# A change to a kernel

A Trainium2 kernel in raw Bass. Each change is traced through the code before it is run; then its result is given, and at the end why.

## The inputs

From the reference program:

~~~python
D_MODEL = 1024
BATCH = 1
SEQ = 512
DEPTH = 2
D_MIX = D_MODEL
D_LRU = D_MIX // 2
H_LRU = 8
LRU_BLK = D_LRU // H_LRU
CONV_W = 4
LRU_C = 8.0
D_NSA = D_MIX - D_LRU
HEAD_DIM = 64
N_HEADS = D_NSA // HEAD_DIM
N_KV = 2
GROUP = N_HEADS // N_KV
KV_W = N_KV * HEAD_DIM
CMP_LEN = 32
CMP_STRIDE = 16
CMP_HID = 256
SLC_BLK = 64
SLC_TOPK = 16
WINDOW = 512
WIN_QBLK = 128
SLC_QBLK = 64
ROPE_THETA = 10000.0
EPS = 1e-6
NEG = -1e30
FORCE_BONUS = 1e4
SCALE = HEAD_DIM ** -0.5
D_IN = 2 * D_LRU + 2 * D_NSA + 6 * KV_W + 3 * N_HEADS
kernel_name = 'hymba_griffin_nsa_hybrid'
F32 = jnp.float32
_drawn_inputs = setup_inputs
def setup_inputs(seed: int = 0) -> dict:
    key = jax.random.key(seed)
    ks = jax.random.split(key, 20)
    nrm = lambda k, shape, scale: jax.random.normal(k, shape, dtype=F32) * scale
    u = jax.random.uniform(ks[7], (DEPTH, D_LRU), dtype=F32, minval=0.9, maxval=0.999)
    a0 = u ** (1.0 / LRU_C)
    return {
        'x': nrm(ks[0], (BATCH, SEQ, D_MODEL), 1.0),
        'norm_g': 1.0 + nrm(ks[1], (DEPTH, D_MODEL), 0.02),
        'w_in': nrm(ks[2], (DEPTH, D_MODEL, D_IN), D_MODEL ** -0.5),
        'conv_w': nrm(ks[3], (DEPTH, CONV_W, D_LRU), CONV_W ** -0.5),
        'conv_b': nrm(ks[4], (DEPTH, D_LRU), 0.02),
        'lru_wa': nrm(ks[5], (DEPTH, H_LRU, LRU_BLK, LRU_BLK), LRU_BLK ** -0.5),
        'lru_ba': nrm(ks[6], (DEPTH, D_LRU), 0.02),
        'lru_wi': nrm(ks[8], (DEPTH, H_LRU, LRU_BLK, LRU_BLK), LRU_BLK ** -0.5),
        'lru_bi': nrm(ks[9], (DEPTH, D_LRU), 0.02),
        'lru_lambda': jnp.log(a0) - jnp.log1p(-a0),
        'cmp_pos_k': nrm(ks[10], (DEPTH, CMP_LEN, HEAD_DIM), 0.1),
        'cmp_pos_v': nrm(ks[11], (DEPTH, CMP_LEN, HEAD_DIM), 0.1),
        'cmp_k_w1': nrm(ks[12], (DEPTH, CMP_LEN * HEAD_DIM, CMP_HID), (CMP_LEN * HEAD_DIM) ** -0.5),
        'cmp_k_w2': nrm(ks[13], (DEPTH, CMP_HID, HEAD_DIM), CMP_HID ** -0.5),
        'cmp_v_w1': nrm(ks[14], (DEPTH, CMP_LEN * HEAD_DIM, CMP_HID), (CMP_LEN * HEAD_DIM) ** -0.5),
        'cmp_v_w2': nrm(ks[15], (DEPTH, CMP_HID, HEAD_DIM), CMP_HID ** -0.5),
        'w_out': nrm(ks[16], (DEPTH, D_MIX, D_MODEL), D_MIX ** -0.5),
        'final_g': 1.0 + nrm(ks[17], (D_MODEL,), 0.02),
    }
def setup_inputs(seed=0):
    import zlib
    import numpy as np
    out = dict(_drawn_inputs(seed))
    spreads = {}
    factors = {'norm_g': 4.944,
     'lru_ba': 8.0,
     'lru_bi': 8.0,
     'cmp_pos_k': 8.0,
     'cmp_pos_v': 3.366,
     'final_g': 2.875}
    for name, (base, spread) in spreads.items():
        noise = np.random.default_rng([zlib.crc32(name.encode()), seed]).standard_normal(out[name].shape)
        drawn = base * np.exp(spread * noise) if base else spread * noise
        out[name] = __import__('jax').numpy.asarray(drawn.astype(out[name].dtype))
    for name, factor in factors.items():
        out[name] = (out[name] * factor).astype(out[name].dtype)
    return out
~~~

## The kernel

This version passes the check below. Parts that the changes do not touch are left out, as marked.

~~~python
from contextlib import ExitStack
import numpy as np
import concourse.bass as bass
from concourse import mybir
F32, F32R, BF16 = mybir.dt.float32, mybir.dt.float32r, mybir.dt.bfloat16
ALU, ACT, AX = mybir.AluOpType, mybir.ActivationFunctionType, mybir.AxisListType
P = 128
D_MODEL, SEQ, DEPTH = 1024, 512, 2
D_LRU = D_NSA = 512
LRU_BLK, CONV_W = 64, 4
HD, N_KV, GROUP = 64, 2, 4
CMP_LEN, CMP_STRIDE, CMP_HID = 32, 16, 256
EPS, BIG = 1e-6, 1e30
KT = D_MODEL // P
TT = SEQ // P
CT = D_LRU // P
NC = SEQ // CMP_STRIDE - CMP_LEN // CMP_STRIDE + 1
NPAIR = CMP_LEN // 2
NBLK = N_KV * NC
NCOL = NBLK + 2
HT = CMP_HID // P
COL_U, COL_GL, COL_Q, COL_GN = 0, 512, 1024, 1536
COL_KC, COL_VC, COL_KS, COL_VS, COL_KW, COL_VW, COL_GATE = 2048, 2176, 2304, 2432, 2560, 2688, 2816
N_GATE, GATE_COLS = 24, 32
PG, PFG, PCW, PCB, PBA, PBI, PLAM, NPAR = 0, 16, 24, 56, 64, 72, 80, 88
N_STAGE, N_RING, N_SLOT, N_E, N_SWP = 4, 3, 4, 6, 2
N_PAIR_COL = 2 * P
N_START = KT
PIECES = ((8, 8) + (4,) * 8 + (2, 0), (8, 8, 8) + (4,) * 9)
COEFS_AT = {1: ((0, 0), (0, 1)), 3: ((1, 0), (1, 1)), 5: ((2, 0),), 7: ((2, 1),), 9: ((3, 0),), 11: ((3, 1),)}
GATED_AT = {6: 0, 8: 1, 10: 2}
X_ON_ACT, N_WARM, N_IDLE = (1, 2, 4, 6), 10, 6
HALF = KT * P // 2
FIRST, SECOND, LAST = "kc", "vc", "vw"
GROUPS = [(0, 0), (0, 1), (0, 2), (1, 2), (1, 0), (1, 1), (2, 0), (2, 2), (2, 1), (3, 2), (3, 0), (3, 1)]
def group_order(i):
    return [group for group in GROUPS if group[0] == i]
def group_end(key):
    if key[0] == "C":
        return (key[1], 2) if key[2] == 1 else None
    return key[1:3] if key[3:] == (1, key[1]) else None
def probs_before(i, b, pair):
    if i == 0:
        return []
    if i == 1 or (i, b) == (2, 0):
        return [(i - 1, 0, pair), (i - 1, 1, pair)]
    return [(i, 0, pair)] if b else [(i - 1, 1, pair)]
def score_steps():
    steps = []
    for i in range(TT):
        heads = [(pair, r) for pair in range(2) for r in range(2)]
        if i < 2:
            n = 2 - i
            steps += [(i, (0, 1), tuple(heads[at:at + n])) for at in range(0, 4, n)]
        else:
            steps += [(i, (b,), (head,)) for b in range(2) for head in heads]
    return steps
def parts(step):
    return [(b, *head) for head in step[2] for b in step[1]]
def exp_parts(step, n):
    if len(step[1]) == 1:
        return [(0, n)]
    return [(at, g) for at, part in enumerate(parts(step)) if part[0] == n for g in range(N_KV)]
def tile_sets():
    def unit(i, b, pair):
        return [("P", i, b, pair, k) for k in (i, *range(i))]
    sets = [[*unit(0, 0, 0), *unit(0, 1, 0), *unit(0, 0, 1), *unit(0, 1, 1)], [("C", 0), ("C", 1)]]
    sets += [[*unit(1, 1, pair), *unit(1, 0, pair)] for pair in range(2)]
    sets += [[*unit(2, b, pair), *[("C", 2 + b)] * pair] for b in range(2) for pair in range(2)]
    return sets + [unit(3, b, pair) for b in range(2) for pair in range(2)]
SETS = tile_sets()
FAR = {tiles[0] for tiles in SETS[2:-1]}
UNIT_SET = {key[1:4]: n for n, tiles in enumerate(SETS) for key in tiles if key[0] == "P"}
def attention(l):
    pieces = [("F", ("Z", l, f"gn{r}"), p) for r in range(4) for p in range(KT)]
# ... lines 76 to 79 left out
    s, taken, closing, splits, tanhs, silus, finals = [], 0, [], 0, [], [], []
    def add(*some):
        s.extend((st[0], l, *st[1:]) for st in some)
    def fill(n):
        nonlocal taken, splits
        for st in pieces[taken:taken + n]:
            s.append(st)
            if st[0] == "G":
                if st[4] == CT - 1:
                    closing.append(("GE", *st[2:4]))
            elif st[2] == KT - 1 and st[1][0] == "Z":
                closing.append(("FE", st[1][2]))
                splits += 1
            elif st[1][0] == "OL" and st[2] % CT == CT - 1:
                closing.append(("OLE", 2 * st[1][2] + st[2] // CT))
                splits += st[2] == KT - 1
                splits += st[1:] == (("OL", DEPTH - 1, KT // 2 - 1), KT - 1)
        taken += n
    def close():
        for st in closing:
            add(st)
            if st[0] == "FE":
                tanhs.append(("TANH", st[1]))
                silus.append(("SG", st[1]))
            if st[0] == "GE" and st[2] == 1:
                add(("FMEAN", st[1]))
                finals.append(("FSCALE", st[1]))
        closing.clear()
    def split(kind):
        for _ in range(splits):
            add((kind,))
    def exps(step, half):
        return ("EX", step, half)
    def ended(n):
        last = {}
        for at, tiles in enumerate(SETS):
            for key in tiles:
                last[(key[1], 2) if key[0] == "C" else key[1:3]] = at + 1
        return [group for group in GROUPS if last[group] == n]
    fill(2)
    add(("TURN", LAST), ("TURNE", LAST))
    fill(N_START - 2)
    close()
    split("HI")
    add(*tanhs, ("CS2",), *silus)
    split("LO")
    splits = 0
    tanhs, silus, late = [], [], None
    for n, tiles in enumerate(SETS, 1):
        before = PIECES[l][n - 1]
        turns = [("T", key) for key in tiles if key not in FAR]
        gaps = max(1, len(turns) - 1)
        share = [before * (gaps - at) // gaps - before * (gaps - at - 1) // gaps for at in range(gaps)] + [0]
        for at, turn in enumerate(turns):
            add(turn)
            if at == 0:
                if late:
                    add(late)
                if n == len(SETS) - 1:
                    add(*(("K", *group) for group in COEFS_AT[n]), *(("KR", *group) for group in COEFS_AT[n]))
                add(*(("O", *group) for group in ended(n - 1)))
                if n == 1:
                    add(*(("K", *group) for group in COEFS_AT[n]), *(("KR", *group) for group in COEFS_AT[n]))
            if at == min(1, len(turns) - 1):
                add(*tanhs)
                if n < len(SETS) and SETS[n][0] in FAR:
                    add(("D", SETS[n][0]))
                if 1 < n < len(SETS) - 1:
                    add(*(("K", *group) for group in COEFS_AT.get(n, ())), *(("KR", *group) for group in COEFS_AT.get(n, ())))
                add(*silus)
                tanhs, silus = [], []
                if n in GATED_AT:
                    add(("Y", GATED_AT[n]), ("YH", "n", GATED_AT[n]))
            fill(share[at])
        split("HI")
        lows, splits = splits, 0
        if n in GATED_AT:
            add(("YL", "n", GATED_AT[n]))
        late = None
        if steps:
            a, b = steps.pop(0), steps.pop(0)
            add(("S", a), ("MX", a, 0), ("MX", a, 1))
            close()
            add(("S", b), ("MX", b, 0), ("MX", b, 1), exps(a, 0), exps(a, 1), exps(b, 0))
            late = exps(b, 1)
        else:
            close()
        add(*(("W", key) for key in tiles))
        if n < len(SETS) and SETS[n][0] in FAR:
            add(("DX", SETS[n][0]))
        add(*(("LO",) for _ in range(lows)))
    i = TT - 1
    add(*(("O", *group) for group in ended(len(SETS))), ("Y", i), ("YH", "n", i), ("YL", "n", i))
    while taken < len(pieces):
        fill(CT if taken % CT == 0 else CT - taken % CT)
        split("HI")
        lows, splits = splits, 0
        close()
        add(*(("LO",) for _ in range(lows)))
        if len(finals) > 1:
            add(finals.pop(0))
    add(*finals)
    return s
def schedule():
    s = []
    for l in range(DEPTH):
        def z(name, early=()):
            if early:
                s.extend([("ZP", l, name, 0, KT // 2), *((st[0], l, *st[1:]) for st in early), ("ZP", l, name, KT // 2, KT)])
            else:
                s.append(("ZP", l, name, 0, KT))
            s.extend([("Z", l, name), ("HI", l)])
        def c1(kv, *parts):
            s.extend(("C1", l, kv, part) for part in parts)
        def add(*steps):
            s.extend((st[0], l, *st[1:]) for st in steps)
# ... lines 196 to 259 left out
def stem(name):
    return name.rstrip("0123")
def ends_chunk(st):
    return st[0] in ("Z", "ON") or (st[0] == "F" and st[2] == KT - 1)
def chunk_of(st):
    return st[1] if st[0] == "F" else st
class Plan:
    def __init__(self, sched):
        self.split = []
# ... lines 269 to 284 left out
            elif k == "S" and st[2] == score_steps()[1]:
# ... lines 286 to 312 left out
        for at, st in enumerate(sched):
# ... lines 314 to 339 left out
        self.exps, self.exps_of, count = [], {}, 0
# ... lines 341 to 350 left out
        self.turn_no = {key: n for n, key in enumerate(self.turns)}
        self.turn_bank, self.bank_turns = [], []
        for key in self.turns:
            place = [tiles.index(key[1:]) - (tiles[0] in FAR) for tiles in SETS[-2:] if key[1:] in tiles]
            self.turn_bank.append(place[0] if place else 0)
            earlier = [n for n, bank in enumerate(self.turn_bank[:-1]) if bank == self.turn_bank[-1]]
            self.bank_turns.append(earlier[-1] if earlier else -1)
        self.near_no = dict(self.turn_no)
        self.far = [(st[1], *st[2]) for st in sched if st[0] == "D"]
        self.far_no = {key: n for n, key in enumerate(self.far)}
        self.weighed = [(st[1], *st[2]) for st in sched if st[0] == "W"]
        self.weigh_no = {key: n for n, key in enumerate(self.weighed)}
        places = {tile: n for tiles in SETS for n, tile in enumerate(tiles)}
        self.place = [places[key[1:]] for key in self.weighed]
        self.group_span = {}
        for n, key in enumerate(self.weighed):
            group = (key[0], key[2], 2) if key[1] == "C" else (key[0], *key[2:4])
            self.group_span[group] = (self.group_span.get(group, (n,))[0], n)
        self.groups = [st[1:] for st in sched if st[0] == "O"]
        self.group_no = {key: n for n, key in enumerate(self.groups)}
        self.coefs = [st[1:] for st in sched if st[0] == "K"]
        self.coef_no = {key: n for n, key in enumerate(self.coefs)}
        self.silus = {key: n for n, key in enumerate(st[1:] for st in sched if st[0] == "SG")}
        self.staged_at, count = {}, [0] * N_STAGE
        for n, key in enumerate(self.loads):
            count[n % N_STAGE] += 16 * self.pieces(key)
            self.staged_at[key] = count[n % N_STAGE]
    @staticmethod
    def pieces(key):
        if key[0] in ("ON", "OT"):
            return 2
        return 2 if key[0] == "Z" and stem(key[2]) in ("q", "gn") else 1
    @staticmethod
    def z_keys(key):
        return [key] if key[0] == "Z" else [(key[0], key[1], 2 * key[2] + mm) for mm in range(2)]
    @staticmethod
    def use(uses, key, who, banks, bank=None):
        def last(bank):
            return max((n for n, u in enumerate(uses) if u[2] == bank), default=-1)
        if bank is None:
            bank = min(range(banks), key=last)
        uses.append((key, who, bank, last(bank)))
    def freed(self, uses, n):
        who = uses[n][1]
        return who, sum(u[1] == who for u in uses[:n + 1])
def hybrid_trunk(nc, x, norm_g, w_in, conv_w, conv_b, lru_wa, lru_ba, lru_wi, lru_bi, lru_lambda,
# ... lines 397 to 404 left out
    with ctx:
        def sb(name, shape, dt=F32):
            return ctx.enter_context(nc.sbuf_tensor(name, shape, dt))
        def sem(name):
            return ctx.enter_context(nc.semaphore(name))
        def psum(name, n):
            return [ctx.enter_context(nc.psum_tensor(f"{name}{k}", [P, SEQ], F32)) for k in range(n)]
# ... lines 412 to 425 left out
        E = sb("E", [P, N_E, SEQ])
        swp = sb("swp", [P, N_SWP, SEQ])
# ... lines 428 to 434 left out
        hb, hid = sb("hb", [P, HT, NCOL]), sb("hid", [P, HT, NBLK])
# ... lines 436 to 442 left out
        soft = sb("soft", [P, 5, 8])
        nsp, psp = sb("nsp", [P, 8]), sb("psp", [P, 8])
        hba, hbi = sb("hba", [P, 8]), sb("hbi", [P, 8])
        ms, mhalf, rt = sb("ms", [P, TT]), sb("mhalf", [P, TT]), sb("rt", [P, TT])
        x_sq, table = sb("x_sq", [P, TT]), sb("table", [P, 1])
        par_row, pos_row = E[:, 0, 0:P], E[:, 0, P:2 * P]
        flat = cmpb[:, :].rearrange("p (j c) -> p j c", c=NCOL)
        sc = cmpb[:, 0:TT * 8 * NC].rearrange("p (i h c) -> p i h c", i=TT, c=NC)
        fin_sq, fin_ms, fin_rt = sb("fin_sq", [P, TT, 2]), sb("fin_ms", [P, TT]), sb("fin_rt", [P, TT])
        x_tok = probs[:, :, :].rearrange("p (t a) n -> p t (a n)", t=TT)
        dump = [E[:, 2:4, :], E[:, 4:6, :], silu_g[:, 0:2, :], silu_g[:, 2:4, :]]
        sq_tmp, sq_acc, spread_c = swp[:, 0, :], upad[:, CONV_W - 1:], [upad[:, CONV_W - 1:], probsT[:, N_SLOT, :]]
        coef_t, coef_rows = sb("coef_t", [P, 2, 32]), nc.dram_tensor("coef_rows", (2, 32, P), F32).ap()
        diag = probs[:, 0, :]
        UC, A = [probs[:, 0, :], probs[:, 1, :]], [probs[:, 2, :], probs[:, 3, :]]
        M, IU = [probs[:, 4, :], probs[:, 5, :]], [probs[:, 6, :], probs[:, 7, :]]
        THR, THI, TH, SQ = (probsT[:, n, :] for n in range(4))
        yn_hi, yn_lo = q_st[:, 0:GROUP, :], q_st[:, GROUP:2 * GROUP, :]
        z_ps, s_ps, t_ps = psum("z_ps", 2), psum("s_ps", 2), psum("t_ps", 2)
        (o_ps,), (a_ps,) = psum("o_ps", 1), psum("a_ps", 1)
        x_banks = [*t_ps, *s_ps, o_ps]
        o_banks, z_banks, aux_banks = [o_ps, a_ps], [*z_ps, o_ps], [a_ps, s_ps[1]]
        score_banks, turn_banks = [s_ps, [z_ps[1], t_ps[1]]], [t_ps[0], *s_ps, t_ps[1]]
        x_in = [sem(f"x_in{c}") for c in range(TT)]
        norm_in, par_in, tab_in, small_in = sem("norm_in"), sem("par_in"), sem("tab_in"), sem("small_in")
# ... lines 468 to 478 left out
        consts, lam_ok, exp_lam, lru_par = sem("consts"), sem("lam_ok"), sem("exp_lam"), sem("lru_par")
        x_new, h_hi_ok, h_lo_ok = sem("x_new"), sem("h_hi_ok"), sem("h_lo_ok")
        squared, sq_added, root_ok, diag_ok = sem("squared"), sem("sq_added"), sem("root_ok"), sem("diag_ok")
        gate_tanh, silu_ok = sem("gate_tanh"), sem("silu_ok")
        conv_ok, a_ok, th_ok, sq_ok, m_ok, root_m = sem("conv_ok"), sem("a_ok"), sem("th_ok"), sem("sq_ok"), sem("m_ok"), sem("root_m")
        ylru_ok, ylru_hi, ylru_lo = sem("ylru_ok"), sem("ylru_hi"), sem("ylru_lo")
        flat_ok, flat_act, hid_in, hid_tanh, hid_ok = sem("flat_ok"), sem("flat_act"), sem("hid_in"), sem("hid_tanh"), sem("hid_ok")
        rot_ok, rope_hi, rope_lo, swapped = sem("rot_ok"), sem("rope_hi"), sem("rope_lo"), [sem(f"swapped{k}") for k in range(N_SWP)]
        cs_sub, cs_exp, cs_ok = sem("cs_sub"), sem("cs_exp"), sem("cs_ok")
        min_ok, exp_ok, coef_ok, o_done = sem("min_ok"), sem("exp_ok"), sem("coef_ok"), sem("o_done")
        coef_out, spread_in = [sem(f"coef_out{k}") for k in range(2)], [sem(f"spread_in{k}") for k in range(2)]
        pt_act, pv_done = sem("pt_act"), sem("pv_done")
        blocks_ok, landed = sem("blocks_ok"), sem("landed")
        ynsa_ok, ynsa_hi, ynsa_lo = sem("ynsa_ok"), sem("ynsa_hi"), sem("ynsa_lo")
        fin_g, fin_squared, fin_read, fin_mean, fin_root = (sem("fin_g"), sem("fin_squared"), sem("fin_read"), sem("fin_mean"),
                                                            sem("fin_root"))
        fin_act, fin_dve = sem("fin_act"), sem("fin_dve")
        z_free, a_free = {"dve": z_dve, "out": x_new, "fin": fin_read}, {"dve": a_dve, "act": a_act}
        N_CONST = 10
        def wait_x(eng, m):
            by_act = m in X_ON_ACT
            eng.wait_ge(x_copied_act if by_act else x_copied, sum((k in X_ON_ACT) == by_act for k in range(m + 1)))
        def wait_z(eng, key):
            before = plan.z[z_no[key]][3]
            if before >= 0:
                who, count = plan.freed(plan.z, before)
                eng.wait_ge(z_free[who], count)
        def wait_aux(eng, key):
            before = plan.aux[aux_no[key]][3]
            if before >= 0:
                who, count = plan.freed(plan.aux, before)
                eng.wait_ge(a_free[who], count)
        def z_bank(key):
            return z_banks[plan.z[z_no[key]][2]]
        def aux_bank(key):
            return aux_banks[plan.aux[aux_no[key]][2]]
        def e_slot(key):
            return E[:, e_no[key] % N_E, :]
        def stage_of(key):
            return stage[:, load_no[key] % N_STAGE, :]
        def gate_part(key):
            return stage_of(key)[:, 0:KT * GATE_COLS].rearrange("p (k n) -> p k n", k=KT)
        def hi_count(n):
            return sum(key[2] != "gate" for key in plan.split[:n + 1])
        def split_into(n):
            key, slot = plan.split[n], n % N_RING
            if key[0] == "OT":
                return [h[:, 2 * key[2]:2 * key[2] + 2, :].rearrange("p a n -> p (a n)") for h in (h_hi, h_lo)]
            return [w_hi[:, slot, :], w_lo[:, slot, :]]
        def fin_half(t, c):
            return xT[:, c * CT:(c + 1) * CT, t * P:(t + 1) * P]
        def out_half(t, c):
            return out[0][t * P:(t + 1) * P, c * SEQ:(c + 1) * SEQ].rearrange("p (m j) -> p m j", j=P)
        def per_layer(things, l):
            return len(things) // DEPTH * l
        def wait_low(eng, n):
            eng.wait_ge(lo_dve, n + 1)
            if n < 2:
                eng.wait_ge(lo_pool, n + 1)
        def prob_cols(i, b):
            return b * (i + 1) * P if i < 2 else 0
        def wait_turned(eng, key):
            eng.wait_ge(pt_act, near_no[key] + 1)
        def wait_landed(eng, f):
            eng.wait_ge(landed, 64 * (f + 1))
        def slot_of(key):
            return probsT[:, plan.place[weigh_no[key]], :]
        def wait_slot(eng, key):
            n = weigh_no[key]
            before = [m for m in range(n) if plan.place[m] == plan.place[n]]
            if before:
                eng.wait_ge(pv_done, before[-1] + 1)
        def turn_bank(n):
            return turn_banks[plan.turn_bank[n]]
        def wait_turn_bank(eng, n):
            old = plan.bank_turns[n]
            if plan.turn_bank[n]:
                eng.wait_ge(exp_ok, plan.exps[per_layer(plan.steps, plan.turns[n][0] + 1) - (plan.turn_bank[n] < 3)])
            if old >= 0:
                wait_turned(eng, plan.turns[old])
        def scored(m, g):
            return score_banks[m % 2][g]
        def o_bank(l, i, b):
            return o_banks[group_no[(l, i, b)] % 2]
        def flat_in(eng, l, kv, g):
            name, c = ("kc", "vc")[kv], 2 * l + kv
            eng.wait_ge(z_dve, plan.freed(plan.z, z_no[("Z", l, name)])[1])
            if c >= 1:
                eng.wait_ge(a_full, aux_no[("C1", (c - 1) // 2, (c - 1) % 2)] + 1)
            if kv == 0 and l >= 1:
                eng.wait_ge(t_full, per_layer(plan.turns, l))
            tokens = e_slot((l, name))[g * HD:(g + 1) * HD, :].rearrange("p (c j h) -> p h j c", j=NPAIR // 2, h=2)
            for h in range(2):
# ... lines 572 to 577 left out
            return ins
        def x_part(eng, c):
            cols = slice(c * 2 * P, (c + 1) * 2 * P)
            eng.dma_start(x_tok[:, :, cols], x[0].rearrange("(t p) n -> p t n", p=P)[:, :, cols]).then_inc(x_in[c], 16)
        def chunk_done(n):
            return z_no[plan.z_keys(plan.split[n])[-1]] + 1
        block = ctx.enter_context(nc.Block())
        @block.sync
        def _(sync):
            def load(n):
                key = plan.loads[n]
                if n >= N_STAGE:
                    old = plan.loads[n - N_STAGE]
                    if old[0] == "C1":
                        if old[3] == 3:
                            sync.wait_ge(a_full, aux_no[old[:3]] + 1)
                        else:
                            sync.wait_ge(cmp_used, 3 * (2 * old[1] + old[2]) + old[3] + 1)
                    else:
                        sync.wait_ge(hi_split, hi_count(split_no[old]))
                        wait_low(sync, split_no[old])
                slot, done = stage_of(key), staged[n % N_STAGE]
                if key[0] == "C1":
                    _, l, kv, c = key
                    w = (cmp_k_w1, cmp_v_w1)[kv][l]
                    sync.dma_start(slot.rearrange("p (j n) -> p j n", j=4),
                                   w[c * 4 * P:(c + 1) * 4 * P, :].rearrange("(j p) n -> p j n", p=P)).then_inc(done, 16)
                    return
                if key[0] == "OT":
                    _, l, r = key
                    for g in range(N_KV):
                        at = D_LRU + (g * GROUP + r) * HD
                        sync.dma_start(slot[g * HD:(g + 1) * HD, :], w_out[l][at:at + HD, :]).then_inc(done, 16)
                    return
                dst = slot.rearrange("p (k n) -> p k n", k=KT)
                if key[0] in ("OL", "ON"):
                    _, l, j = key
                    dst2 = slot.rearrange("p (k n) -> p k n", k=CT)
                    cols = w_out[l][:, j * 2 * P:(j + 1) * 2 * P]
                    if key[0] == "OL":
                        sync.dma_start(dst2, cols[0:D_LRU, :].rearrange("(k p) n -> p k n", p=P)).then_inc(done, 16)
                        return
                    for g in range(N_KV):
                        sync.dma_start(dst2[g * HD:(g + 1) * HD, :, :],
                                       cols[D_LRU + g * GROUP * HD:D_LRU + (g + 1) * GROUP * HD, :]
                                       .rearrange("(r d) n -> d r n", d=HD)).then_inc(done, 16)
                    return
                _, l, name = key
                w = w_in[l].rearrange("(k p) n -> p k n", p=P)
                if stem(name) in ("q", "gn"):
                    at = (COL_Q if stem(name) == "q" else COL_GN) + int(name[-1]) * HD
                    for g in range(N_KV):
                        src = w[:, :, at + g * GROUP * HD:at + g * GROUP * HD + HD]
                        sync.dma_start(dst[:, :, g * HD:(g + 1) * HD], src).then_inc(done, 16)
                elif name == "gate":
                    sync.dma_start(gate_part(key),
                                   w[:, :, COL_GATE + N_GATE - GATE_COLS:COL_GATE + N_GATE]).then_inc(done, 16)
                else:
                    at = {"u": COL_U, "gl": COL_GL, "kc": COL_KC, "vc": COL_VC, "ks": COL_KS, "vs": COL_VS,
                          "kw": COL_KW, "vw": COL_VW}[stem(name)]
                    at += int(name[-1]) * P if name[-1].isdigit() else 0
                    sync.dma_start(dst, w[:, :, at:at + P]).then_inc(done, 16)
# ... lines 640 to 678 left out
            for at, st in enumerate(sched):
                kind = st[0]
                if st == ("CS2", DEPTH - 1):
                    sync.wait_ge(rot_ok, len(plan.rope))
                    for c, tab in enumerate((cosT, sinT)):
                        sync.dma_start(tab[:, :], final_g[c * SEQ:(c + 1) * SEQ].partition_broadcast(P)).then_inc(fin_g, 16)
                elif kind == "FSCALE":
                    t = st[2]
                    for c, done in enumerate((fin_act, fin_dve)):
                        if t < TT - 1 or c == 1:
                            sync.wait_ge(done, t + 1)
                            sync.dma_start(out_half(t, c), fin_half(t, c)).then_inc(stored, 16)
                elif kind == "DX":
                    key = (st[1], *st[2])
                    f = far_no[key]
                    sync.wait_ge(blocks_ok, f + 1)
                    wait_slot(sync, key)
                    for a in range(4):
                        sync.dma_start(slot_of(key)[:, a * P:(a + 1) * P],
                                       swp[32 * a:32 * a + 32, f % N_SWP, :].rearrange("b (c n) -> b c n", c=4)).then_inc(landed, 16)
                while n < len(plan.loads) and plan.load_at[n] <= at:
                    load(n)
                    if plan.loads[n][0] == "OL" and plan.loads[n][2] == 0 and plan.loads[n][1] + 1 < DEPTH:
                        small_weights(plan.loads[n][1] + 1)
                    n += 1
            sync.wait_ge(stored, 16 * 2 * TT)
        @block.gpsimd
        def _(pool):
            links = [0]
            def link(ins):
                links[0] += 1
                ins.then_inc(pool_link, 1)
                pool.wait_ge(pool_link, links[0])
# ... lines 712 to 748 left out
            def add_square(tag, m):
                n = tag * KT + m
                pool.wait_ge(squared, n + 1)
                if m == 0:
                    pool.tensor_copy(sq_acc, sq_tmp).then_inc(sq_added, 1)
                else:
                    pool.wait_ge(sq_added, n)
                    pool.tensor_tensor(sq_acc, sq_acc, sq_tmp, ALU.add).then_inc(sq_added, 1)
            def root(tag):
                if tag < 0:
                    pool.wait_ge(x_mean, 1)
                else:
                    pool.wait_ge(a_dve, plan.freed(plan.aux, aux_no[("ss", tag)])[1])
                pool.tensor_tensor(rt[:, :], ms[:, :], mhalf[:, :], ALU.pow).then_inc(root_ok, 1)
# ... lines 763 to 767 left out
            for st in sched:
# ... lines 769 to 774 left out
                elif kind == "SWAP":
# ... lines 776 to 778 left out
                    if n >= N_SWP:
                        pool.wait_ge(rot_ok, n - N_SWP + 1)
                    if name == "ks" and l >= 1:
                        pool.wait_ge(sq_added, KT * l)
                    for a in range(4):
                        pool.dma_start(swp[32 * a:32 * a + 32, n % N_SWP, :],
                                       e_slot((l, name))[32 * (a ^ 1):32 * (a ^ 1) + 32, :]).then_inc(swapped[n % N_SWP], 16)
                elif kind == "K":
                    _, l, i, b = st
                    n = plan.coef_no[(l, i, b)]
                    pool.wait_ge(coef_ok, n + 1)
                    if n >= 2:
                        pool.wait_ge(spread_in[b], 32 * (n // 2))
                    pool.dma_start(coef_rows[b].rearrange("h (a q) -> a h q", a=4), coef_t[:, b, :]).then_inc(coef_out[b], 16)
                elif kind == "KR":
                    _, l, i, b = st
# ... lines 795 to 802 left out
                    for g in range(N_KV):
                        pool.dma_start(spread_c[b][g * HD:(g + 1) * HD, :].rearrange("p (r q) -> p r q", r=GROUP),
                                       coef_rows[b][0:8, :].rearrange("(r g) q -> g r q", g=N_KV)[g].partition_broadcast(HD)).then_inc(spread_in[b], 16)
                elif kind == "FMEAN":
                    t = st[2]
# ... lines 808 to 810 left out
        def _(act):
            def split_hi(n):
                key = plan.split[n]
                if key[2] == "gate":
                    return
                act.wait_ge(staged[load_no[key] % N_STAGE], plan.staged_at[key])
                if key[0] == "OT":
                    act.wait_ge(z_full, z_no[("Z", key[1], f"gn{GROUP - 1}")] + 1)
                elif n >= N_RING:
                    act.wait_ge(z_full, chunk_done(n - N_RING))
                act.activation(split_into(n)[0], stage_of(key), ACT.Copy).then_inc(hi_split, 1)
            def norm_tile(tag, m):
                n = tag * KT + m
                if tag + 1 < DEPTH:
                    col = PG + KT + n
                    act.activation(h_hi[:, m, :], xT[:, m, :], ACT.Copy, scale=par[:, col:col + 1]).then_inc(h_hi_ok, 1)
                if n >= 1:
                    act.wait_ge(sq_added, n)
                act.activation(sq_tmp, xT[:, m, :], ACT.Square).then_inc(squared, 1)
            def rstd_in(tag):
                act.wait_ge(a_full, aux_no[("rb", tag)] + 1)
                act.activation(rstd[:, :], aux_bank(("rb", tag))[:, :], ACT.Copy).then_inc(a_act, 1)
            def evicted(l, name):
                act.wait_ge(z_dve, plan.freed(plan.z, z_no[("Z", l, name)])[1])
# ... lines 835 to 840 left out
            def x_squares(t):
                act.activation(dump[t].rearrange("p a n -> p (a n)"), x_tok[:, t, :], ACT.Square,
                               accum_out=x_sq[:, t:t + 1]).then_inc(x_squared, 1)
            def x_hi(m):
                act.wait_ge(x_turned, m + 1)
                act.activation(h_hi[:, m, :], x_banks[m % 5][:, :], ACT.Copy, scale=par[:, PG + m:PG + m + 1]).then_inc(h_hi_ok, 1)
            def x_copy(m):
                act.wait_ge(h_lo_ok, m + 1)
                act.activation(xT[:, m, :], x_banks[m % 5][:, :], ACT.Copy).then_inc(x_copied_act, 1)
            def half_hi(n, half, done):
                cols = slice(half * HALF, (half + 1) * HALF)
                act.activation(w_hi[:, n, cols], stage[:, n, cols], ACT.Copy).then_inc(done, 1)
# ... lines 853 to 875 left out
            for st in sched:
# ... lines 877 to 936 left out
                elif kind == "SILUT":
                    c = 2 * st[1] + st[2]
                    act.wait_ge(hid_in, c + 1)
                    act.activation(hid[:, :, :], hb[:, :, 0:NBLK], ACT.Tanh, scale=0.5).then_inc(hid_tanh, 1)
                elif kind == "RHI":
                    _, l, name = st
# ... lines 943 to 1011 left out
        def _(dve):
            links = [0]
            def link(ins):
                links[0] += 1
                ins.then_inc(dve_link, 1)
                dve.wait_ge(dve_link, links[0])
            def square_mean(t):
                dve.wait_ge(fin_squared, 2 * t + 2)
                dve.scalar_tensor_tensor(out=fin_ms[:, t:t + 1], in0=fin_sq[:, t, 0:1], scalar=EPS, in1=fin_sq[:, t, 1:2],
                                         op0=ALU.add, op1=ALU.add).then_inc(fin_mean, 1)
            def h_low(tag, m):
                n = (tag + 1) * KT + m
                dve.wait_ge(h_hi_ok, n + 1)
                dve.scalar_tensor_tensor(out=h_lo[:, m, :], in0=xT[:, m, :], scalar=par[:, PG + n:PG + n + 1],
                                         in1=h_hi[:, m, :].bitcast(F32), op0=ALU.mult, op1=ALU.subtract).then_inc(h_lo_ok, 1)
            def split_lo(n):
                key = plan.split[n]
                if key[2] == "gate":
                    dve.wait_ge(staged[load_no[key] % N_STAGE], plan.staged_at[key])
                    if key[1] >= 1:
                        dve.wait_ge(z_full, z_no[("Z", key[1] - 1, "gate")] + 1)
# ... lines 1033 to 1039 left out
            def mean_square(tag):
                dve.wait_ge(a_full, aux_no[("ss", tag)] + 1)
                dve.tensor_scalar(ms[:, :], aux_bank(("ss", tag))[:, 0:TT], 1.0 / D_MODEL, EPS, ALU.mult, ALU.add).then_inc(a_dve, 1)
            def diagonal(tag):
                dve.wait_ge(root_ok, tag + 2)
                for t in range(TT):
                    ins = dve.tensor_scalar(diag[:, t * P:(t + 1) * P], ident[:, :], rt[:, t:t + 1], None, ALU.mult)
                ins.then_inc(diag_ok, 1)
            def wait_e(key):
# ... lines 1049 to 1059 left out
                elif stem(name) in ("gl", "gn"):
                    dve.wait_ge(silu_ok, plan.silus[(l, name)] + 1)
                elif stem(name) == "y":
                    dve.wait_ge(ynsa_lo, TT * l + int(name[-1]) + 1)
# ... lines 1064 to 1083 left out
            def lambda_in():
                dve.wait_ge(a_dve, 3)
                dve.tensor_scalar(hba[:, :], par[:, PBA:PBA + 8], 0.5, None, ALU.mult)
                dve.tensor_scalar(hbi[:, :], par[:, PBI:PBI + 8], 0.5, None, ALU.mult)
                link(dve.tensor_scalar(LG, lam, -1.0, None, ALU.mult))
                dve.tensor_tensor(soft[:, 1, :], lam, LG, ALU.max).then_inc(lam_ok, 1)
# ... lines 1090 to 1105 left out
            def x_copy(m):
                dve.wait_ge(x_turned, m + 1)
                dve.tensor_copy(xT[:, m, :], x_banks[m % 5][:, :]).then_inc(x_copied, 1)
# ... lines 1109 to 1111 left out
            def split_lo_half(n):
                hi, lo = split_into(n)
                dve.tensor_tensor(lo[:, 0:HALF], stage_of(plan.split[n])[:, 0:HALF], hi[:, 0:HALF].bitcast(F32), ALU.subtract).then_inc(lo_dve, 1)
            def x_low(m):
                dve.wait_ge(h_hi_ok, m + 1)
                dve.scalar_tensor_tensor(out=h_lo[:, m, :], in0=x_banks[m % 5][:, :], scalar=par[:, PG + m:PG + m + 1],
                                         in1=h_hi[:, m, :].bitcast(F32), op0=ALU.mult, op1=ALU.subtract).then_inc(h_lo_ok, 1)
# ... lines 1119 to 1143 left out
            def spread(v):
                return v[:, :, :].rearrange("p i (h a) -> p (i h) a", a=1).to_broadcast([P, TT * 8, NC])
            for st in sched:
# ... lines 1147 to 1163 left out
                if kind == "SG":
                    _, l, name = st
                    sg = silu_g[:, int(name[-1]), :]
                    dve.wait_ge(gate_tanh, plan.silus[(l, name)] + 1)
                    dve.scalar_tensor_tensor(out=sg, in0=sg, scalar=1.0, in1=e_slot((l, name)),
                                             op0=ALU.add, op1=ALU.mult).then_inc(silu_ok, 1)
# ... lines 1170 to 1179 left out
                    def tap(j):
                        c = PCW + (CONV_W * l + j) * CT + t
                        return upad[:, j:j + SEQ], par[:, c:c + 1]
# ... lines 1183 to 1197 left out
                elif kind == "SCAN":
# ... lines 1199 to 1202 left out
                    link(dve.tensor_tensor_scan(UC[t % 2], A[t % 2], IU[t % 2], 0.0, ALU.mult, ALU.add))
                    dve.wait_ge(silu_ok, plan.silus[(l, f"gl{t}")] + 1)
                    dve.scalar_tensor_tensor(out=UC[t % 2], in0=UC[t % 2], scalar=0.5, in1=silu_g[:, t, :],
                                             op0=ALU.mult, op1=ALU.mult).then_inc(ylru_ok, 1)
# ... lines 1207 to 1221 left out
                elif kind == "SILU1":
                    _, l, kv = st
                    key = ("C1T", l, kv)
                    dve.wait_ge(a_full, aux_no[key] + 1)
                    dve.tensor_copy(hb[:, :, :], aux_bank(key)[:, 0:HT * NCOL].rearrange("p (m c) -> p m c", m=HT)).then_inc(a_dve, 1)
                    dve.wait_ge(a_dve, plan.freed(plan.aux, aux_no[key])[1])
                    for m in range(HT):
# ... lines 1229 to 1235 left out
                elif kind == "HIDE":
# ... lines 1237 to 1240 left out
                    if kv == 0:
                        dve.tensor_scalar(kc_bd[0:HD, 0:NC], bank[0:HD, 0:NC], 0.5, None, ALU.mult)
                        dve.tensor_scalar(kc_bd[HD:P, NC:2 * NC], bank[HD:P, NC:2 * NC], 0.5, None, ALU.mult).then_inc(a_dve, 1)
                    else:
                        dve.tensor_scalar(vc_sb[0:NBLK, 0, :], bank[0:NBLK, 0:HD], half_of[0:NBLK, 0:1], None, ALU.mult)
                        dve.tensor_scalar(vc_sb[0:NBLK, 1, :], bank[0:NBLK, 0:HD], half_of[0:NBLK, 1:2], None, ALU.mult).then_inc(a_dve, 1)
                elif kind == "CMPE":
                    _, l, name = st
# ... lines 1249 to 1254 left out
                elif kind == "ROPE":
# ... lines 1256 to 1259 left out
                    dve.wait_ge(tab_in, 16 * 5)
                    dve.wait_ge(swapped[n % N_SWP], 64 * (n // N_SWP + 1))
                    turned = swp[:, n % N_SWP, :]
                    dve.tensor_tensor(turned, turned, sinT[:, :], ALU.mult)
# ... lines 1264 to 1294 left out
                elif kind == "MX":
                    _, l, step, g = st
                    m, many, W = step_no[(l, *step)], len(parts(step)), P * (step[0] + 1)
                    if g == 0 and m >= 2:
                        dve.wait_ge(exp_ok, plan.exps[m - 1])
                    dve.wait_ge(s_full, N_KV * m + g + 1)
                    dve.tensor_reduce(mn[:, m % 2, g, 0:many], scored(m, g)[:, 0:many * W].rearrange("p (h w) -> p h w", h=many),
                                      AX.X, ALU.min).then_inc(min_ok, 1)
                elif kind == "D":
# ... lines 1304 to 1307 left out
                    if f >= N_SWP:
                        wait_landed(dve, f - N_SWP)
                    dve.transpose(swp[:, f % N_SWP, :].rearrange("p (c h a) -> p c h a", c=4, h=4),
                                  probs[:, 4 * pair:4 * pair + 4, c0:c0 + P].rearrange("p h (b c) -> p c h b", c=4)).then_inc(blocks_ok, 1)
                elif kind == "K":
                    _, l, i, b = st
# ... lines 1314 to 1322 left out
                    link(dve.tensor_tensor(c8, c8, gate, ALU.mult))
                    dve.transpose(coef_t[:, n % 2, :], coef[:, :]).then_inc(coef_ok, 1)
                elif kind == "O":
                    _, l, i, b = st
# ... lines 1327 to 1344 left out
                elif kind == "Y":
                    _, l, i = st
                    e = e_slot((l, f"y{i}")).rearrange("p (r q) -> p r q", r=GROUP)
                    dve.wait_ge(silu_ok, plan.silus[(l, "gn3")] + 1)
                    dve.wait_ge(o_done, group_no[(l, *group_order(i)[-1])] + 1)
                    dve.scalar_tensor_tensor(out=e, in0=e, scalar=0.5, in1=silu_g[:, :, i * P:(i + 1) * P],
# ... lines 1351 to 1373 left out
                elif kind == "FSCALE":
                    t = st[2]
                    dve.wait_ge(fin_root, t + 1)
                    dve.wait_ge(fin_read, 2 * t + 2)
                    dve.tensor_scalar(fin_half(t, 1), fin_half(t, 1), fin_rt[:, t:t + 1], None, ALU.mult).then_inc(fin_dve, 1)
        @block.tensor
        def _(pe):
# ... lines 1381 to 1415 left out
            def gate_chunk(key):
                n = split_no[key]
                bank = z_bank(key)
                wait_low(pe, n)
                wait_z(pe, key)
                for step in range(KT // 4):
                    for j in range(4):
                        k = 4 * step + j
                        ins = pe.matmul(bank[j * GATE_COLS:(j + 1) * GATE_COLS, :], gate_w[:, k, :], xT[:, k, :],
                                        start=(step == 0), stop=(step == KT // 4 - 1), skip_group_check=True)
                ins.then_inc(z_full, 1)
# ... lines 1427 to 1445 left out
            def sum_squares(tag):
                wait_aux(pe, ("ss", tag))
                pe.wait_ge(o_done, per_layer(plan.groups, tag + 1))
                pe.wait_ge(exp_ok, plan.exps[per_layer(plan.steps, tag + 1)])
                pe.wait_ge(sq_added, KT * (tag + 1))
                for t in range(TT):
                    ins = pe.matmul(aux_bank(("ss", tag))[:, t:t + 1], sq_acc[:, t * P:(t + 1) * P], ones[:, 0:1], start=True, stop=True)
                ins.then_inc(a_full, 1)
            def spread_rstd(tag):
                wait_aux(pe, ("rb", tag))
                pe.wait_ge(diag_ok, tag + 2)
                pe.matmul(aux_bank(("rb", tag))[:, :], ones[:, :], diag, start=True, stop=True).then_inc(a_full, 1)
            def scores(l, step):
                i, branches, heads = step
                m, W = step_no[(l, *step)], P * (i + 1)
                if m >= 2:
                    pe.wait_ge(exp_ok, plan.exps[m - 1])
                if m == per_layer(plan.steps, l) + 1:
                    who, count = plan.freed(plan.z, plan.z_before[l])
# ... lines 1465 to 1469 left out
                if i == 0:
                    last = rope_no[(l, f"q{max(2 * pair + r for pair, r in heads)}")]
                    pe.wait_ge(rope_hi, last + 1)
                    pe.wait_ge(rope_lo, last + 1)
                many, wide = len(parts(step)), len(branches) * W
# ... lines 1475 to 1533 left out
            def turn_x(m):
                if m % 2 == 0:
                    pe.wait_ge(x_in[m // 2], 16)
                if m >= 5:
                    wait_x(pe, m - 5)
                for t in range(TT):
                    ins = pe.transpose(x_banks[m % 5][:, t * P:(t + 1) * P], x_tok[:, t, m * P:(m + 1) * P], ident[:, :])
                ins.then_inc(x_turned, 1)
            def turn_params():
                pe.wait_ge(par_in, 16 * 9)
                wait_x(pe, 3)
                pe.transpose(aux_bank("params")[:, 0:NPAR], par_row[0:NPAR, :], ident[0:NPAR, 0:NPAR]).then_inc(a_full, 1)
                wait_aux(pe, "pos")
                n_pos = 2 * DEPTH * NPAIR
                pe.transpose(aux_bank("pos")[:, 0:n_pos], pos_row[0:n_pos, :], ident[0:n_pos, 0:n_pos]).then_inc(a_full, 1)
            n_norm = DEPTH * KT
            pe.wait_ge(first_consts, 1)
            def idle(n):
                for _ in range(n):
                    pe.transpose(z_ps[1][:, 0:P], ident[:, :], ident[:, :])
# ... lines 1554 to 1660 left out
_INS = ["x", "norm_g", "w_in", "conv_w", "conv_b", "lru_wa", "lru_ba", "lru_wi", "lru_bi", "lru_lambda",
        "cmp_pos_k", "cmp_pos_v", "cmp_k_w1", "cmp_k_w2", "cmp_v_w1", "cmp_v_w2", "w_out", "final_g"]
def rope_tables():
    inv = np.float32(1.0) / np.float32(10000.0) ** (np.arange(0, HD, 2, dtype=np.float32) / np.float32(HD))
    ang = (np.arange(SEQ, dtype=np.float32)[:, None] * inv[None, :].astype(np.float32)).astype(np.float32)
    c, s = np.cos(ang).T.astype(np.float32), np.sin(ang).T.astype(np.float32)
    return np.ascontiguousarray(np.concatenate([c] * 4)), np.ascontiguousarray(np.concatenate([s, -s] * 2))
def kernel(**inputs):
    import concourse.bacc as bacc
    from concourse.bass_utils import run_bass_kernel_spmd
    nc = bacc.Bacc("TRN2", target_bir_lowering=False, num_devices=1)
    arrays, args = {}, []
    named = [(name, np.ascontiguousarray(inputs[name])) for name in _INS]
    for name, a in [*named, *zip(("rope_cos", "rope_sin"), rope_tables())]:
        arrays[f"in_{name}"] = a
        args.append(nc.dram_tensor(f"in_{name}", a.shape, mybir.dt.from_np(a.dtype), kind="ExternalInput").ap())
    args.append(nc.dram_tensor("out", (1, SEQ, D_MODEL), F32, kind="ExternalOutput").ap())
    hybrid_trunk(nc, *args)
    return run_bass_kernel_spmd(nc, [arrays], core_ids=[0]).results[0]["out"]
~~~

## The check

Each version is built for the chip and then run in the instruction-level simulator with its race detector on. The run must end, and the outputs must be finite and agree with the reference within bounds. A version can fail by a data race, a semaphore race, a deadlock, NaN or inf, wrong values, a read of memory that it has not written, or a refusal by the build. The simulator fills memory that was never written with NaN and refuses most reads of bytes that still belong to an earlier tile.

## Change 1, to the kernel above

~~~diff
--- before.py
+++ after.py
@@ -23,11 +23,13 @@
 COL_KC, COL_VC, COL_KS, COL_VS, COL_KW, COL_VW, COL_GATE = 2048, 2176, 2304, 2432, 2560, 2688, 2816
 N_GATE, GATE_COLS = 24, 32
 PG, PFG, PCW, PCB, PBA, PBI, PLAM, NPAR = 0, 16, 24, 56, 64, 72, 80, 88
-N_STAGE, N_RING, N_SLOT, N_E, N_SWP = 4, 3, 4, 6, 2
+N_STAGE, N_RING, N_SLOT, N_E, N_SWP = 4, 3, 5, 6, 2
 N_PAIR_COL = 2 * P
 N_START = KT
 PIECES = ((8, 8) + (4,) * 8 + (2, 0), (8, 8, 8) + (4,) * 9)
 COEFS_AT = {1: ((0, 0), (0, 1)), 3: ((1, 0), (1, 1)), 5: ((2, 0),), 7: ((2, 1),), 9: ((3, 0),), 11: ((3, 1),)}
+LATE_O = (4, 6, 8)
+LATE_HI = (4, 6, 8)
 GATED_AT = {6: 0, 8: 1, 10: 2}
 X_ON_ACT, N_WARM, N_IDLE = (1, 2, 4, 6), 10, 6
 HALF = KT * P // 2
@@ -123,8 +125,8 @@
     split("HI")
     add(*tanhs, ("CS2",), *silus)
     split("LO")
-    splits = 0
-    tanhs, silus, late = [], [], None
+    splits = lows = 0
+    tanhs, silus, late, owed, ready = [], [], None, [], []
     for n, tiles in enumerate(SETS, 1):
         before = PIECES[l][n - 1]
         turns = [("T", key) for key in tiles if key not in FAR]
@@ -135,24 +137,32 @@
             if at == 0:
                 if late:
                     add(late)
+                if n - 1 in LATE_HI:
+                    split("HI")
+                    lows, splits = splits, 0
                 if n == len(SETS) - 1:
                     add(*(("K", *group) for group in COEFS_AT[n]), *(("KR", *group) for group in COEFS_AT[n]))
-                add(*(("O", *group) for group in ended(n - 1)))
+                add(*(("O", *group) for group in owed + ended(n - 1)[:1 if n - 1 in LATE_O else None]))
+                owed = ended(n - 1)[1:] if n - 1 in LATE_O else []
                 if n == 1:
                     add(*(("K", *group) for group in COEFS_AT[n]), *(("KR", *group) for group in COEFS_AT[n]))
+                if n == 2:
+                    add(*tanhs)
+                    tanhs = []
             if at == min(1, len(turns) - 1):
                 add(*tanhs)
                 if n < len(SETS) and SETS[n][0] in FAR:
-                    add(("D", SETS[n][0]))
-                if 1 < n < len(SETS) - 1:
-                    add(*(("K", *group) for group in COEFS_AT.get(n, ())), *(("KR", *group) for group in COEFS_AT.get(n, ())))
-                add(*silus)
-                tanhs, silus = [], []
+                    add(("D", SETS[n][0]), ("DX", SETS[n][0]))
+                if n < 3:
+                    add(*silus)
+                    silus = []
+                tanhs, ready, silus = [], silus, []
                 if n in GATED_AT:
                     add(("Y", GATED_AT[n]), ("YH", "n", GATED_AT[n]))
             fill(share[at])
-        split("HI")
-        lows, splits = splits, 0
+        if n not in LATE_HI:
+            split("HI")
+            lows, splits = lows + splits, 0
         if n in GATED_AT:
             add(("YL", "n", GATED_AT[n]))
         late = None
@@ -160,21 +170,27 @@
             a, b = steps.pop(0), steps.pop(0)
             add(("S", a), ("MX", a, 0), ("MX", a, 1))
             close()
-            add(("S", b), ("MX", b, 0), ("MX", b, 1), exps(a, 0), exps(a, 1), exps(b, 0))
+            add(("S", b), ("MX", b, 0), ("MX", b, 1), exps(a, 0), exps(a, 1), exps(b, 0), *ready)
+            if 1 < n < len(SETS) - 1:
+                add(*(("K", *group) for group in COEFS_AT.get(n, ())), *(("KR", *group) for group in COEFS_AT.get(n, ())))
             late = exps(b, 1)
         else:
             close()
         add(*(("W", key) for key in tiles))
-        if n < len(SETS) and SETS[n][0] in FAR:
-            add(("DX", SETS[n][0]))
         add(*(("LO",) for _ in range(lows)))
+        lows = 0
     i = TT - 1
-    add(*(("O", *group) for group in ended(len(SETS))), ("Y", i), ("YH", "n", i), ("YL", "n", i))
+    last = [*(("O", *group) for group in ended(len(SETS))), ("Y", i), ("YH", "n", i), ("YL", "n", i)]
+    if taken >= len(pieces):
+        add(*last)
+        last = []
     while taken < len(pieces):
         fill(CT if taken % CT == 0 else CT - taken % CT)
         split("HI")
         lows, splits = splits, 0
         close()
+        add(*last)
+        last = []
         add(*(("LO",) for _ in range(lows)))
         if len(finals) > 1:
             add(finals.pop(0))
@@ -360,7 +376,7 @@
         self.far_no = {key: n for n, key in enumerate(self.far)}
         self.weighed = [(st[1], *st[2]) for st in sched if st[0] == "W"]
         self.weigh_no = {key: n for n, key in enumerate(self.weighed)}
-        places = {tile: n for tiles in SETS for n, tile in enumerate(tiles)}
+        places = {tile: N_SLOT - 1 if tile in FAR and at % 2 == 0 else n for at, tiles in enumerate(SETS) for n, tile in enumerate(tiles)}
         self.place = [places[key[1:]] for key in self.weighed]
         self.group_span = {}
         for n, key in enumerate(self.weighed):
@@ -452,7 +468,7 @@
         x_tok = probs[:, :, :].rearrange("p (t a) n -> p t (a n)", t=TT)
         dump = [E[:, 2:4, :], E[:, 4:6, :], silu_g[:, 0:2, :], silu_g[:, 2:4, :]]
         sq_tmp, sq_acc, spread_c = swp[:, 0, :], upad[:, CONV_W - 1:], [upad[:, CONV_W - 1:], probsT[:, N_SLOT, :]]
-        coef_t, coef_rows = sb("coef_t", [P, 2, 32]), nc.dram_tensor("coef_rows", (2, 32, P), F32).ap()
+        coef_t, coef_rows = hb[:, :, 0:32], nc.dram_tensor("coef_rows", (2, 32, P), F32).ap()
         diag = probs[:, 0, :]
         UC, A = [probs[:, 0, :], probs[:, 1, :]], [probs[:, 2, :], probs[:, 3, :]]
         M, IU = [probs[:, 4, :], probs[:, 5, :]], [probs[:, 6, :], probs[:, 7, :]]
@@ -488,7 +504,7 @@
         min_ok, exp_ok, coef_ok, o_done = sem("min_ok"), sem("exp_ok"), sem("coef_ok"), sem("o_done")
         coef_out, spread_in = [sem(f"coef_out{k}") for k in range(2)], [sem(f"spread_in{k}") for k in range(2)]
         pt_act, pv_done = sem("pt_act"), sem("pv_done")
-        blocks_ok, landed = sem("blocks_ok"), sem("landed")
+        blocks_ok, landed = sem("blocks_ok"), [sem(f"landed{k}") for k in range(2)]
         ynsa_ok, ynsa_hi, ynsa_lo = sem("ynsa_ok"), sem("ynsa_hi"), sem("ynsa_lo")
         fin_g, fin_squared, fin_read, fin_mean, fin_root = (sem("fin_g"), sem("fin_squared"), sem("fin_read"), sem("fin_mean"),
                                                             sem("fin_root"))
@@ -540,7 +556,7 @@
         def wait_turned(eng, key):
             eng.wait_ge(pt_act, near_no[key] + 1)
         def wait_landed(eng, f):
-            eng.wait_ge(landed, 64 * (f + 1))
+            eng.wait_ge(landed[f % 2], 64 * (f // 2 + 1))
         def slot_of(key):
             return probsT[:, plan.place[weigh_no[key]], :]
         def wait_slot(eng, key):
@@ -695,7 +711,7 @@
                     wait_slot(sync, key)
                     for a in range(4):
                         sync.dma_start(slot_of(key)[:, a * P:(a + 1) * P],
-                                       swp[32 * a:32 * a + 32, f % N_SWP, :].rearrange("b (c n) -> b c n", c=4)).then_inc(landed, 16)
+                                       swp[32 * a:32 * a + 32, f % N_SWP, :].rearrange("b (c n) -> b c n", c=4)).then_inc(landed[f % 2], 16)
                 while n < len(plan.loads) and plan.load_at[n] <= at:
                     load(n)
                     if plan.loads[n][0] == "OL" and plan.loads[n][2] == 0 and plan.loads[n][1] + 1 < DEPTH:
~~~

### Trace

1. The hunks in order.
   - `N_SLOT` goes from 4 to 5; `LATE_O` and `LATE_HI` are new.
   - `attention` start: `lows`, `owed` and `ready` are initialised.
   - The turn loop: HI splits after sets 4, 6 and 8 move into the next set, some `O` steps are delayed, tanhs of set 2 move earlier, `DX` moves next to `D`, `K`/`KR` and later `SG` steps move after the exps.
   - The tail: the last `O`, `Y`, `YH`, `YL` follow the first remaining fill.
   - `places`: far tiles of even sets take slot 4.
   - `coef_t` becomes `hb[:, :, 0:32]`.
   - `landed` becomes two semaphores, in the creation, the wait and the increment.

2. Sets and slots. `SETS` has 12 entries: index 0 has four `P` tiles, index 1 has two `C` tiles, and indices 2 to 11 have four tiles each. `FAR` is the first tile of indices 2 to 10. Even indices go to slot 4, odd ones to slot 0; the near tiles of those sets keep 1 to 3. Set 11 uses 0 to 3. `spread_c[1]` is `probsT[:, N_SLOT, :]`, now slot 5, so slot 4 no longer holds coefficients. The declaration of `probsT` is left out. If it follows `N_SLOT` it grows by one 2 KiB row, less 256 bytes freed from `coef_t`; the total cannot be formed from the printed lines.

3. Can an earlier `DX` overwrite a tile still being weighed? For index 2 slot 4 has no earlier user in layer 0. For index 3 slot 0 was last used by `("C", 0)`, weighed at n=2; its `DX` is at n=3. Index 8 follows index 6 in slot 4, weighed at n=7, with `DX` at n=8. `wait_slot` finds the last earlier use by `plan.place` and waits for `pv_done`. In layer 1, index 2 finds layer 0's index 10. Set 11's slot 0 follows index 9. The waited weighing is always earlier in the schedule, so SP does not wait on work behind its own loads.

4. Is `landed` still unambiguous? Each far tile adds 4 × 16 = 64 to `landed[f % 2]`. f=0 waits for 64 on semaphore 0, f=1 for 64 on semaphore 1, f=2 for 128 on semaphore 0; f=17 waits for 576 on semaphore 1. `D` for f≥2 calls `wait_landed(dve, f - N_SWP)`, so f-2 has landed before `blocks_ok` lets f's DMAs start. Two tiles in flight use different semaphores. The Trainium skill warns that two DMAs sharing one semaphore can meet a wait early; this split removes that case.

5. `O` order. `ended` gives (0,0),(0,1) for 1; (0,2),(1,2) for 2; (1,0),(1,1) for 4; (2,0),(2,2) for 6; (2,1),(3,2) for 8; (3,0) for 10; (3,1) for 12. The new places are n=2, n=3, then (1,0) at 5, (1,1) at 6, (2,0) at 7, (2,2) at 8, (2,1) at 9, (3,2) at 10, (3,0) at 11 and (3,1) at the tail. The order is still `GROUPS`, so the bank parity in `o_bank` is unchanged.

6. Can a delayed `O` deadlock against a weighing that needs its bank? (2,0) is number 6 and is weighed from n=5; its bank predecessor (1,0) is evicted at the start of n=5. (2,2) is weighed at n=6 after (1,1) at n=6. (2,1) starts at 7 after (2,0); (3,2) at 8 after (2,2); (3,0) at 9 after (2,1); (3,1) at 11 after (3,2) at 10. Every eviction precedes the weighing in the schedule. `weigh`'s own waits are partly left out.

7. `Y` and coefficients. `Y(0)` at n=6 needs (0,2) from n=3; `Y(1)` at 8 needs (1,1) from 6; `Y(2)` at 10 needs (2,1) from 9. For `spread_c`, (2,0) is spread at the end of 5 after `O(1,0)`, and (2,1) at the end of 7 after `O(1,1)`. (3,0) at 9 follows `O(2,0)`, and (3,1) at 11 follows `O(2,1)`. Each `O` comes after its own `K`.

8. Does the later `K` lose an order? It formerly preceded `MX` on DVE, and the exps follow the minima; it now follows `MX`. If exp row sums shared one buffer across row tiles, a later exp could overwrite them. The buffer and `K`'s first lines are left out, so no overlap is shown.

9. Does `coef_t` in `hb` collide? `hb` is [128, 2, 64], so each half holds 32 columns. `SILUT` reads it on ACT and signals `hid_tanh`; the DVE lines that use it next are left out. `attention`'s printed steps have no compression step. Before layer 1's `SILU1` writes `hb`, the pool DMA that read the coefficients must be over: the spread follows it through `coef_rows`, and `O` uses the spread. The exact waits in `KR` and `O` are left out; nothing printed contradicts that chain.

10. Are any `SG` steps dropped by `ready`? At n=2 silus are added at once. In layer 0 the pieces finish gn2 in n=2 and gn3 in n=4; the `SG` steps come at the end of n=3 and n=5. In layer 1 gn3 finishes in n=3 and its `SG` comes at the end of n=4. Of 22 score steps, pairs remain in those sets even if one pair is issued beforehand. `Y(0)` at n=6 therefore finds `silu_ok` satisfied. For `E`, if slots follow schedule order, y2 is six places after gn0, whose `SG` is early, so `wait_e` is not shown to wait on itself.

11. Split accounting. After set 4 nothing is split; at set 5 HI is issued for the saved count, `lows` takes it, and the end of set 5 issues `lows + splits` LO steps before resetting. With `N_RING` 3, a split after a finished chunk fills a slot two chunks ahead, so a delay of one four-piece set starves no piece.

12. Tail. Layer 0 consumes 8 + 50 = 58 pieces, so a remainder follows if `OL` adds 32 to the 32 gn pieces; those read the LRU half. Layer 1 consumes 8 + 68 = 76. If `G` pieces end that list, the next belong to an early token tile, before `Y(3)` is needed. The list lines, and the point at which the plan returns `o_ps` to the z banks, are left out. (3,1) has odd number 11 or 23 and lies in `a_ps`, so its delay does not itself hold `o_ps`.

13. Correction to step 12: layer 1's tuple is 8+8+8 plus nine fours, 60, so 68 pieces are consumed in all. The remainder argument is unchanged.

14. The riskiest new access is the early `DX` write into slot 4 or 0; `wait_slot(sync, key)` closes it, with the `landed` parity matching. The remaining risks are the unseen row-sum order and the space total. The forecast is that the version passes.

Verdict before the run: it passes the check (chance of passing: 76 in 100).

### Result

The version passed the check. It also gave the right result on a Trainium2 chip.

## Why change 1 passed

A near version failed with a semaphore race:

~~~text
SemaphoreRace: PE (I-4281) waits for semaphore $182 landed >= 64, which can be met by SP (I-188) (incremented it to 16), SP (I-189) (incremented it to 32), SP (I-190) (incremented it to 48), SP (I-191) (incremented it to 64) and also by SP (I-190) (incremented it to 48), SP (I-191) (incremented it to 64), SP (I-198) (incremented it to 80), SP (I-199) (incremented it to 96): on hardware the wait may pass after either.
~~~

From that version to this one:

~~~diff
--- before.py
+++ after.py
@@ -505,5 +505,5 @@
         coef_out, spread_in = [sem(f"coef_out{k}") for k in range(2)], [sem(f"spread_in{k}") for k in range(2)]
         pt_act, pv_done = sem("pt_act"), sem("pv_done")
-        blocks_ok, landed = sem("blocks_ok"), sem("landed")
+        blocks_ok, landed = sem("blocks_ok"), [sem(f"landed{k}") for k in range(2)]
         ynsa_ok, ynsa_hi, ynsa_lo = sem("ynsa_ok"), sem("ynsa_hi"), sem("ynsa_lo")
         fin_g, fin_squared, fin_read, fin_mean, fin_root = (sem("fin_g"), sem("fin_squared"), sem("fin_read"), sem("fin_mean"),
@@ -557,5 +557,5 @@
             eng.wait_ge(pt_act, near_no[key] + 1)
         def wait_landed(eng, f):
-            eng.wait_ge(landed, 64 * (f + 1))
+            eng.wait_ge(landed[f % 2], 64 * (f // 2 + 1))
         def slot_of(key):
             return probsT[:, plan.place[weigh_no[key]], :]
@@ -712,5 +712,5 @@
                     for a in range(4):
                         sync.dma_start(slot_of(key)[:, a * P:(a + 1) * P],
-                                       swp[32 * a:32 * a + 32, f % N_SWP, :].rearrange("b (c n) -> b c n", c=4)).then_inc(landed, 16)
+                                       swp[32 * a:32 * a + 32, f % N_SWP, :].rearrange("b (c n) -> b c n", c=4)).then_inc(landed[f % 2], 16)
                 while n < len(plan.loads) and plan.load_at[n] <= at:
                     load(n)
~~~

The riskiest point is two far tiles in flight at once. `DX` now follows `D`, and `places` alternates far tiles between slots 4 and 0. In the kernel before the change every far tile had slot 0, so `wait_slot` held the next tile's DMAs until the previous far tile had been weighed. Now tile 1 takes slot 0, whose previous user is `("C", 0)`, so nothing makes its copies wait for tile 0 to land.

The near version kept one `landed`. Its message shows the result: PE waits for 64, which four increments by I-188 to I-191 can meet, or I-190 and I-191 together with I-198 and I-199. Each tile adds 64 and only `DX` increments `landed`, so these are the copies of tile 0 and the first two of tile 1.

The rule comes from the message and from the Trainium skill's DMA page: DMAs in flight together that share a semaphore can fill each other's count, so a wait for less than their total can pass before a slot's data has landed; the page's advice is one semaphore per in-flight slot.

`landed[f % 2]`, with the wait `64 * (f // 2 + 1)`, gives neighbouring tiles different semaphores. Tile f+2 reuses one, but `wait_landed(dve, f - N_SWP)` precedes its transpose, and SP waits for `blocks_ok` before copying. Tile f's 64 is therefore complete before tile f+2 can add to it. The near version on a chip: not run.

The trace in hindsight. The forecast was right. Step 4 decided it, with the right cause, though it did not say that the alternating slots removed the older order.

Step 2 is false in its tile count: "indices 2 to 11 have four tiles each". Indices 4 and 6 have three, because `[("C", 2 + b)] * pair` is empty for pair 0; their near tiles use slots 1 and 2. Step 12 is false in "8 + 68 = 76"; step 13 corrects it to 8 + 60 = 68.

Steps 2, 6, 8, 9, 10 and 12 rested partly on left-out lines. The pass settles, for the check, that the kernel fits and that the moved `K`, the `coef_t` overlay and the tail raised no fault.

To carry over. When a change gives successive DMA tiles separate slots or issues them earlier, check whether the old slot wait was also what kept their increments apart on a shared semaphore, and whether each tile in flight now has its own.
